# A change to a kernel

A Trainium2 kernel in raw Bass. Each change is traced through the code before it is run; then its result is given, and at the end why.

## The inputs

From the reference program:

~~~python
D_MODEL = 1024
BATCH = 1
SEQ = 256
DEPTH = 2
CTX_LEN = 256
GRID_W = 64
N_DIR = 2
N_BRANCH = 3
BRANCH_WIDTH = 512
RMS_EPS = 1e-6
NEG_INF = -1e30
RWKV_HEAD = 64
RWKV_HEADS = BRANCH_WIDTH // RWKV_HEAD
RWKV_DECAY_LORA = 64
RWKV_A_LORA = 64
RWKV_V_LORA = 32
RWKV_G_LORA = 128
RWKV_LNX_EPS = 64e-5
NA_HEAD = 64
NA_HEADS = BRANCH_WIDTH // NA_HEAD
NA_WIN_R = 8
NA_WIN_C = 16
NA_QC = 16
NA_BAND = NA_QC + NA_WIN_C
NA_NCB = GRID_W // NA_QC
MLSTM_HEADS = 4
MLSTM_DQK = 64
MLSTM_DV = BRANCH_WIDTH // MLSTM_HEADS
MLSTM_CHUNK = 64
GATE_CAP = 15.0
ROPE_ROT = MLSTM_DQK // 4
ROPE_BASE = 10000.0
N_EXPERTS = 64
TOP_K = 8
N_GROUPS = 8
TOPK_GROUPS = 4
D_EXPERT = 128
D_SHARED = 256
ROUTED_SCALE = 2.5
RWKV_COLS = 3 * BRANCH_WIDTH + N_DIR * RWKV_DECAY_LORA + N_DIR * RWKV_A_LORA + RWKV_G_LORA
NA_COLS = 3 * BRANCH_WIDTH
MLSTM_QK = MLSTM_HEADS * MLSTM_DQK
MLSTM_COLS = 2 * MLSTM_QK + 2 * BRANCH_WIDTH + 2 * N_DIR * MLSTM_HEADS
GATE_COLS = N_BRANCH * D_MODEL
~~~

The reference program's inputs, by name, type and shape:

~~~text
x: float32 [1, 256, 1024]
c: float32 [1, 1024]
ctx: float32 [1, 256, 1024]
c_ctx: float32 [1024]
w_ada: float32 [2, 1024, 6144]
b_ada: float32 [2, 6144]
norm1_g: float32 [2, 1024]
norm2_g: float32 [2, 1024]
w_in: float32 [2, 1024, 8080]
rw_mu: float32 [2, 1920]
rw_w0: float32 [2, 2, 512]
rw_w2: float32 [2, 2, 64, 512]
rw_a0: float32 [2, 2, 512]
rw_a2: float32 [2, 2, 64, 512]
rw_k_k: float32 [2, 512]
rw_k_a: float32 [2, 512]
rw_r_k: float32 [2, 8, 64]
rw_g2: float32 [2, 128, 512]
rw_lnx_g: float32 [2, 512]
rw_lnx_b: float32 [2, 512]
rw_v0: float32 [1, 512]
rw_v1: float32 [1, 512, 32]
rw_v2: float32 [1, 32, 512]
na_qn_g: float32 [2, 64]
na_kn_g: float32 [2, 64]
na_rpb: float32 [2, 8, 15, 31]
ml_i_bias: float32 [2, 2, 4]
ml_f_bias: float32 [2, 2, 4]
ml_norm_g: float32 [2, 512]
w_branch: float32 [2, 3, 512, 1024]
w_out: float32 [2, 1024, 1024]
moe_router: float32 [2, 1024, 64]
moe_bias: float32 [2, 64]
moe_w_gate: float32 [2, 64, 1024, 128]
moe_w_up: float32 [2, 64, 1024, 128]
moe_w_down: float32 [2, 64, 128, 1024]
sh_w_gate: float32 [2, 1024, 256]
sh_w_up: float32 [2, 1024, 256]
sh_w_down: float32 [2, 256, 1024]
~~~

## The kernel

This version passes the check below. Parts that the changes do not touch are left out, as marked.

~~~python
from contextlib import ExitStack
import numpy as np
import concourse.bass as bass
from concourse import mybir
F32 = mybir.dt.float32
U32 = mybir.dt.uint32
ALU = mybir.AluOpType
ACT = mybir.ActivationFunctionType
AX = mybir.AxisListType
P = 128
D = 1024
KD = D // P
# ... lines 13 to 17 left out
KC = C // P
GRID_W = 64
HD = 64
HEADS = C // HD
L = 64
# ... lines 23 to 43 left out
DECAY = float(np.exp(-0.5))
LEVELS = (1, 2, 4, 8, 16, 32)
R_T, K_T, V_T, WD_T, AD_T, GD_T, GATE_T = 0, 4, 8, 12, 13, 14, 15
NQ_T, NK_T, MQ_T, MK_T, MO_T = 0, 4, 8, 10, 12
PAR = {}
def _par_layout():
    at = 0
# ... lines 51 to 59 left out
    at = 0
# ... lines 61 to 72 left out
        at, n = CST[name]
# ... lines 74 to 76 left out
    half = np.arange(P) // HD
# ... lines 78 to 82 left out
    inv = (np.float32(10000.0) ** (-np.arange(16, dtype=np.float32) / np.float32(16))).astype(np.float32)
# ... lines 84 to 96 left out
        lev = []
# ... lines 98 to 117 left out
    def __init__(self, sem, base=0):
        self.sem = sem
        self.base = base
    def at(self, n):
        return self.base + n
    def advance(self, n):
        self.base += n
class Kit:
    def __init__(self, nc):
        self.nc, self.free, self.used, self.count = nc, [], [], 0
# ... lines 128 to 142 left out
    def cst(self, name, rows=P):
        at, n = CST[name]
        return self.cst_sb[0:rows, at:at + n]
    def par(self, l, name, rows=P):
        at, n = PAR[name]
# ... lines 148 to 153 left out
    at, g = {2: (1, "n1"), 3: (1, "n1"), 8: (4, "n2"), 9: (4, "n2")}[b]
    for s in range(2):
        last = dve.scalar_tensor_tensor(
            out=k.mod[:, l, s, b * 4:(b + 1) * 4], in0=k.mod[:, l, s, b * 4:(b + 1) * 4], scalar=1.0,
            in1=k.par(l, g)[:, b * 4 - at * KD:(b + 1) * 4 - at * KD], op0=ALU.add, op1=ALU.mult)
# ... lines 159 to 176 left out
        last = pe.matmul(out, k.gate_ring[:, v % k.slots, c], h[:, c], start=c == 0, stop=c == KD - 1)
# ... lines 178 to 204 left out
        psS = ctx.enter_context(nc.psum_tensor("start_ps", [P, 512], F32))
        ps = ctx.enter_context(nc.psum_tensor("mod_ps", [P, 2, 512], F32))
        psT = ctx.enter_context(nc.psum_tensor("modT_ps", [P, ADA_FIRST, 512], F32))
        blocks = [pr[:, 0:8].rearrange("p a t -> p (a t)").rearrange("p (k n) -> p k n", k=KD),
                  pr[:, 8:16].rearrange("p a t -> p (a t)").rearrange("p (k n) -> p k n", k=KD), ring[:, 0], ring[:, 1]]
# ... lines 210 to 251 left out
                    pe.transpose(psT[:, j, 0:P], row[:, j % 2], k.cst("ident")).then_inc(turned.sem, 1)
# ... lines 253 to 292 left out
        def sb(name, shape):
            return ctx.enter_context(nc.sbuf_tensor(f"rt_{name}{l}", shape, F32))
# ... lines 295 to 301 left out
        self.bank = self.psT[:].rearrange("p s (q c) n -> p (s q) (c n)", q=2)
# ... lines 303 to 314 left out
    M = len(segments) * E_ROUTED
# ... lines 316 to 322 left out
        ps = ctx.enter_context(nc.psum_tensor(f"norm_ps{l}", [P, 512], F32))
# ... lines 324 to 428 left out
        ps = ctx.enter_context(nc.psum_tensor(f"win_ps{l}", [P, NB, 512], F32))
        psA = ctx.enter_context(nc.psum_tensor(f"win_psA{l}", [P, 512], F32))
# ... lines 431 to 473 left out
                    pe.transpose(psT[:, 0:P], row[:, a % 2], k.cst("ident")).then_inc(ada_turned.sem, 1)
# ... lines 475 to 577 left out
def operands_of(name, a, left, b, right):
    return {"p1": (lambda: (a(0, 0), b(0, 0))), "p2": (lambda: (a(0, 1), b(1, 0))), "p3": (lambda: (left[:, 3], b(1, 1))),
            "p4": (lambda: (a(1, 1), right[:, 3])), "p5": (lambda: (left[:, 0], right[:, 0])),
            "p6": (lambda: (left[:, 1], right[:, 1])), "p7": (lambda: (left[:, 2], right[:, 2]))}[name]()
def stage_projection_by_seven(nc, k, l, h, pr, pn, vna, vml):
    NBLK, NB = 10, 8
# ... lines 584 to 599 left out
    first_of, pair_of, ends, bank = [], [], [], 0
# ... lines 601 to 604 left out
    copied, added = [], []
# ... lines 606 to 611 left out
        def sb(name, shape):
            return ctx.enter_context(nc.sbuf_tensor(f"win_{name}{l}", shape, F32))
        ps = ctx.enter_context(nc.psum_tensor(f"win_ps{l}", [P, NB, 512], F32))
# ... lines 615 to 754 left out
def stage_attention(nc, k, l, pn, vna, h1):
# ... lines 756 to 758 left out
    NU = len(units)
# ... lines 760 to 770 left out
    with ExitStack() as ctx:
        def sb(name, shape):
            return ctx.enter_context(nc.sbuf_tensor(f"na_{name}{l}", shape, F32))
# ... lines 774 to 787 left out
        psS = ctx.enter_context(nc.psum_tensor(f"na_psS{l}", [P, 4, 512], F32))
        psT = ctx.enter_context(nc.psum_tensor(f"na_psT{l}", [P, 2, 4, P], F32))
        psO = ctx.enter_context(nc.psum_tensor(f"na_psO{l}", [P, NO, 512], F32))
        if NF:
            psG = ctx.enter_context(nc.psum_tensor(f"na_psG{l}", [P, T - c0], F32))
# ... lines 793 to 795 left out
        with nc.Block(no_gpsimd_drain=True) as block:
# ... lines 797 to 859 left out
            def _(dve):
# ... lines 861 to 873 left out
                def scores_out(v):
# ... lines 875 to 878 left out
                    for e in range(2):
                        bank, scale = 2 * (v % 2) + e, rq[:, qt, 2 * hp + e:2 * hp + e + 1]
# ... lines 881 to 981 left out
def stage_mlstm(nc, k, l, pr, pn, vml, h1):
# ... lines 983 to 993 left out
    with ExitStack() as ctx:
        def sb(name, shape):
            return ctx.enter_context(nc.sbuf_tensor(f"ml_{name}{l}", shape, F32))
# ... lines 997 to 1020 left out
        psA = pp("psA", [P, 3, 512])
# ... lines 1022 to 1041 left out
        with nc.Block(no_gpsimd_drain=True) as block:
# ... lines 1043 to 1212 left out
            def _(pe):
# ... lines 1214 to 1226 left out
                for i in range(6):
                    src = g[:, i * P:(i + 1) * P] if i < 4 else gc[:, (i - 4) * P:(i - 3) * P]
# ... lines 1229 to 1286 left out
def stage_rwkv_features(nc, k, l, pr, pn, sg, aa, kk, ka, g, h):
# ... lines 1288 to 1299 left out
    NT = len(order)
    KS, VS = 3, 3 + KC
    FIRST = VS
    def first(t):
# ... lines 1304 to 1311 left out
    with ExitStack() as ctx:
        def sb(name, shape):
            return ctx.enter_context(nc.sbuf_tensor(f"rf_{name}{l}", shape, F32))
# ... lines 1315 to 1327 left out
        ps = ctx.enter_context(nc.psum_tensor(f"rf_ps{l}", [P, 4, 512], F32))
        psK = ctx.enter_context(nc.psum_tensor(f"rf_psK{l}", [P, 2, 512], F32))
        psG = ctx.enter_context(nc.psum_tensor(f"rf_psG{l}", [P, 2, 512], F32))
# ... lines 1331 to 1337 left out
        with nc.Block(no_gpsimd_drain=True) as block:
            @block.sync
            def _(sp):
# ... lines 1341 to 1346 left out
                else:
                    sp.wait_ge(shifted.sem, shifted.at(VS + KC))
                    sp.dma_start(k.d_vf, pr[:, V_T:V_T + KC]).then_inc(vf_moved.sem, 16)
# ... lines 1350 to 1359 left out
            def _(act):
# ... lines 1361 to 1385 left out
                act.activation(pr[:, GD_T, first(GD_T):T], pr[:, GD_T, first(GD_T):T], ACT.Sigmoid).then_inc(act_done.sem, 1)
# ... lines 1387 to 1403 left out
                for c in range(KC):
                    act.wait_ge(klogged.sem, klogged.at(c + 1))
                    act.activation(sq[:, c], sq[:, c], ACT.Exp, scale=-0.5).then_inc(kroot_done.sem, 1)
# ... lines 1407 to 1415 left out
            def _(dve):
# ... lines 1417 to 1445 left out
                def sums(n):
# ... lines 1447 to 1497 left out
            def _(pe):
# ... lines 1499 to 1512 left out
                for n, (kind, d, c) in enumerate(jobs):
# ... lines 1514 to 1523 left out
                    if kind in "wa":
                        src, wt = (pr[:, WD_T], w2) if kind == "w" else (pr[:, AD_T], a2)
# ... lines 1526 to 1530 left out
                    elif kind == "v1":
                        pe.wait_ge(shifted.sem, shifted.at(VS + KC))
                        for i in range(KC):
                            last = pe.matmul(ps[0:32, n % 4], v1[:, i], pr[:, V_T + i], start=i == 0, stop=i == KC - 1)
# ... lines 1535 to 1537 left out
                        last = pe.matmul(o, v2[:, c * P:(c + 1) * P], low[:], start=True, stop=True)
                    last.then_inc(lora_done.sem, 1)
                    fill(BEFORE * KD + sum(map(pieces, range(n))), pieces(n))
        for x, n in zip((w_in, mix_done, sum_done, own_done, shifted, act_done, lora_done, lora_out, vf_moved, kk_raw,
                         ksq_done, ksum_done, kclamped, klogged, kroot_done, kk_done, ka_done, saved),
                        (16, 1, NT, NT, NT, 2, len(jobs), G, 16, KC, KC, KC, KC, KC, KC, KC, KC, 32)):
# ... lines 1544 to 1553 stand in the diff
    NST = T // L
    NV = T // P
    late = l == DEPTH - 1
    outs = range(NCH if late else 0, NST)
    with ExitStack() as ctx:
        def sb(name, shape):
# ... lines 1560 to 1592 stand in the diff
            return seg * NCH + (i if d == 0 else NCH - 1 - i)
        def columns(d, n):
# ... lines 1595 to 1601 stand in the diff
        with nc.Block(no_gpsimd_drain=True) as block:
            @block.scalar
            def _(act):
                def exponentials(d, n):
                    if n:
# ... lines 1607 to 1668 stand in the diff
            def operands(eng, d, n):
                col = columns(d, n)
                w(eng, d, "exps", n)
                eng.tensor_tensor(bb[d][:], kk[:, :, col], aa[:, d, :, col], ALU.mult)
                eng.tensor_tensor(kd[d][:], ka[:, :, col], aa[:, d, :, col], ALU.mult)
                eng.drain()
                eng.tensor_tensor(kd[d][:], kd[d][:], pr[:, K_T:K_T + KC, col], ALU.add)
# ... lines 1676 to 1695 stand in the diff
                    f = j // NCH * NCH + max(j % NCH, NCH - 1 - j % NCH)
                    for d in range(2):
                        w(pool, d, "queries", f)
                    col = slice(j * L, (j + 1) * L)
                    both, key = aa[:, 0, :, col], pr[:, K_T:K_T + KC, col]
                    pool.tensor_tensor(both, both, aa[:, 1, :, col], ALU.add)
                    pool.drain()
                    pool.tensor_tensor(both, both, ka[:, :, col], ALU.mult)
                    pool.drain()
                    pool.tensor_tensor(both, both, key, ALU.add)
                    pool.drain()
                    pool.tensor_tensor(both, both, key, ALU.add)
# ... lines 1708 to 1712 left out
                for n in range(1, NST):
                    for d in range(2):
                        operands(pool, d, n)
                    for j in ready.get(n, ()):
                        if j in outs:
# ... lines 1718 to 1721 left out
            def _(dve):
                for d in range(2):
                    dve.memset(S[d][:], 0.0).then_inc(sem[d]["state"].sem, 1)
                    dve.memset(k.scratch[:, d:d + 1], 0.0).then_inc(sem[d]["yout"].sem, 1)
                dve.drain()
                def level_mask(d, m):
                    lev = k.cst(f"lev{d}").rearrange("p (m n) -> p m n", m=6)[:, m]
# ... lines 1729 to 1748 stand in the diff
                    w(dve, d, "mats", n)
                    kept = k.cst(f"mra{d}").unsqueeze(1).broadcast_to([P, KC, P]).bitcast(U32)
# ... lines 1751 to 1792 stand in the diff
                    step(n)
            @block.tensor
            def _(pe):
                heads = [(h, h // 2, (h % 2) * HD) for h in range(HEADS)]
                def values(j):
# ... lines 1798 to 1937 stand in the diff
        filled.advance(2)
def stage_rwkv_readout(nc, k, l, pr, bonus, g, y, h, late_gates):
    (y_sum, mean_ps, cen, sq_done, var_ps, logged, root_done, bon_ps, bon_out, scaled, affine, out_done, h_in) = k.signals(
        "ro_ysum", "ro_mean", "ro_centred", "ro_sq", "ro_var", "ro_log", "ro_root", "ro_bonus", "ro_bonus_out", "ro_scaled",
        "ro_affine", "ro_out", "ro_h_in")
    t0 = 0 if l == 0 else CTX
    N = T - t0
    def rows(d, c):
        return y[:, d, c, t0 // L:T // L, 0:L]
    def blocks(t):
        return t.rearrange("p (n l) -> p n l", l=L)
    with ExitStack() as ctx:
        def sb(name, n):
            return ctx.enter_context(nc.sbuf_tensor(f"ro_{name}{l}", [P, n, N], F32))
# ... lines 1952 to 1955 left out
        psV = ctx.enter_context(nc.psum_tensor(f"ro_psV{l}", [P, KC, 512], F32))
        psB = ctx.enter_context(nc.psum_tensor(f"ro_psB{l}", [P, 2, 512], F32))
        with nc.Block(no_gpsimd_drain=True) as block:
# ... lines 1959 to 1964 left out
            def _(dve):
                for c in range(KC):
                    dve.tensor_tensor(rows(0, c), rows(0, c), rows(1, c), ALU.add).then_inc(y_sum.sem, 1)
                for c in range(KC):
                    dve.wait_ge(mean_ps.sem, mean_ps.at(c + 1))
                    dve.scalar_tensor_tensor(out=rows(0, c), in0=blocks(psM[:, c % 2, 0:N]), scalar=-1.0 / HD,
                                             in1=rows(0, c), op0=ALU.mult, op1=ALU.add).then_inc(cen.sem, 1)
                for c in range(KC):
                    dve.wait_ge(bon_ps.sem, bon_ps.at(c + 1))
                    dve.tensor_tensor(t1[:, c], psB[:, c % 2, 0:N], pr[:, V_T + c, t0:T], ALU.mult).then_inc(bon_out.sem, 1)
                for c in range(KC):
                    dve.wait_ge(root_done.sem, root_done.at(c + 1))
                    dve.tensor_tensor(rows(0, c), rows(0, c), blocks(root[:, c]), ALU.mult).then_inc(scaled.sem, 1)
# ... lines 1978 to 1985 left out
            def _(act):
                for c in range(KC):
                    act.wait_ge(cen.sem, cen.at(c + 1))
                    act.activation(blocks(sq[:, c]), rows(0, c), ACT.Square).then_inc(sq_done.sem, 1)
# ... lines 1990 to 1993 left out
                for c in range(KC):
                    act.wait_ge(logged.sem, logged.at(c + 1))
                    act.activation(root[:, c], root[:, c], ACT.Exp, scale=-0.5).then_inc(root_done.sem, 1)
# ... lines 1997 to 2003 left out
            def _(pe):
# ... lines 2005 to 2017 left out
                for c in range(KC):
                    pe.wait_ge(sq_done.sem, sq_done.at(c + 1))
                    pe.matmul(psV[:, c, 0:N], k.cst("blk"), sq[:, c], start=True, stop=True).then_inc(var_ps.sem, 1)
# ... lines 2021 to 2030 left out
def stage_merge(nc, k, l, pr, pn, x, h, late_gates, t0, x_source):
# ... lines 2032 to 2036 left out
    NG, NB = 3 * KD, 3 * KC
# ... lines 2038 to 2041 left out
    with ExitStack() as ctx:
# ... lines 2043 to 2047 left out
        psG = ctx.enter_context(nc.psum_tensor(f"mg_psG{l}", [P, 3, 512], F32))
        psY = ctx.enter_context(nc.psum_tensor(f"mg_psY{l}", [P, 3, 512], F32))
# ... lines 2050 to 2163 left out
def stage_moe(nc, k, l, x, t0, gj, ring, h, rt, xg, more_y):
    N = T - t0
    NTT = N // P
    NE, GS = E_ROUTED, E_ROUTED // GROUPS
    NH, NP, NU, UNITS = expert_units(l)
# ... lines 2169 to 2182 left out
    with ExitStack() as ctx:
        def sb(name, shape, dt=F32):
            return ctx.enter_context(nc.sbuf_tensor(f"rt_{name}{l}", shape, dt))
# ... lines 2186 to 2192 left out
        tok = sb("tok", [P, NU], U32)
# ... lines 2194 to 2231 left out
        psT, bank = rt.psT, rt.bank
        psG = ctx.enter_context(nc.psum_tensor(f"xp_psG{l}", [P, 2, 512], F32))
        psY = ctx.enter_context(nc.psum_tensor(f"xp_psY{l}", [P, 2, 512], F32))
        psS = [bank[:, j, 0:2 * NE].rearrange("p (t e) -> p t e", e=NE) for j in range(NTT // 2)]
# ... lines 2236 to 2242 left out
        psU = (psG, psY)
# ... lines 2244 to 2262 left out
        with nc.Block(no_gpsimd_drain=True) as block:
# ... lines 2264 to 2337 left out
            def _(pe):
                for tt in range(NTT):
                    half = rt.halves[tt * P // CTX]
# ... lines 2341 to 2436 left out
                        pe.transpose(psG[:, u % 2, 2 * P:3 * P], a[:, u % 2], k.cst("ident")).then_inc(flipped.sem, 1)
# ... lines 2438 to 2574 left out
                dve.tensor_scalar(dg[:], k.cst("ident", NE)[:, 0:NE], key[0:NE], None, ALU.mult).then_inc(keyed.sem, 1)
# ... lines 2576 to 2699 left out
def stage_combine(nc, k, l, x, t0, gj, h=None, pr=None):
    N = T - t0
    NTT = N // P
# ... lines 2703 to 2709 left out
    diag_done, summed, mixed, turned, x_done, out_done = k.signals(
        "cb_diag", "cb_summed", "cb_mixed", "cb_turned", "cb_x", "cb_out")
# ... lines 2712 to 2729 left out
        ps = ctx.enter_context(nc.psum_tensor(f"cb_ps{l}", [P, 2, KD, P], F32))
# ... lines 2731 to 2812 left out
                        dve.tensor_scalar(diag[:, tt * NP + i], k.cst("ident"), gj[:, n:n + 1], None, ALU.mult
                                          ).then_inc(diag_done.sem, 1)
# ... lines 2815 to 2879 left out
def hybrid_backbone_kernel(nc, d):
# ... lines 2881 to 2890 left out
    with ExitStack() as top:
# ... lines 2892 to 2902 left out
        pn = keep("pn", [P, 16, T])
        x = pn[:, NK_T:NK_T + KD]
        gj = [keep(f"gj{l}", [P, (T if l < DEPTH - 1 else CTX) // P * TOP_K]) for l in range(DEPTH)]
        for l in range(DEPTH):
            t0 = 0 if l < DEPTH - 1 else CTX
            with ExitStack() as lay:
                pr = lay.enter_context(nc.sbuf_tensor(f"pr{l}", [P, 16, T], F32))
# ... lines 2910 to 2963 left out
    def wt(w, cols=None):
# ... lines 2965 to 2975 left out
    blocks = [r, kk, v, np.concatenate([lora, gt], -1), nq, nk_, np.concatenate([mq, mk], -1), mo, nv, mv]
# ... lines 2977 to 3036 left out
~~~

## The check

Each version is built for the chip and then run in the instruction-level simulator with its race detector on. The run must end, and the outputs must be finite and agree with the reference within bounds. A version can fail by a data race, a semaphore race, a deadlock, NaN or inf, wrong values, a read of memory that it has not written, or a refusal by the build. The simulator fills memory that was never written with NaN and refuses most reads of bytes that still belong to an earlier tile.

## Change 1, to the kernel above

~~~diff
--- before.py
+++ after.py
@@ -1544,10 +1544,10 @@
             x.advance(n)
         end_ahead(k, NF)
 def stage_rwkv_scan(nc, k, l, pr, pn, sg, aa, kk, ka, y, h):
-    names = ("exps", "feats", "queries", "mats", "turned", "masked", "tok", "xi", "nn", "first", "onto", "wtout", "inv", "r",
-             "rout", "u", "uout", "s", "rows", "yout", "state")
-    per_step = dict(exps=1, feats=1, queries=1, mats=1, turned=1, masked=1, tok=1, xi=6, nn=6, first=1, onto=1, wtout=5, inv=1,
-                    r=1, rout=1, u=1, uout=1, s=1, rows=1, yout=1, state=1)
+    names = ("exps", "feats", "queries", "mats", "masked", "seconds", "turned", "tok", "xi", "back", "nn", "evens", "odds",
+             "rstate", "r", "rout", "u", "uout", "ystate", "s", "rows", "yout", "state")
+    per_step = dict(exps=1, feats=1, queries=1, mats=1, masked=1, seconds=2, turned=1, tok=1, xi=6, back=6, nn=5, evens=6,
+                    odds=6, rstate=1, r=1, rout=1, u=1, uout=1, ystate=1, s=1, rows=1, yout=1, state=1)
     sem = [dict(zip(names, k.signals(*[f"scan{d}_{n}" for n in names]))) for d in range(2)]
     bonus_done, values_ps, values_out, filled = k.signals("scan_bonus", "scan_values_ps", "scan_values_out", "scan_filled")
     NCH = SEQ // L
@@ -1560,33 +1560,33 @@
             return [ctx.enter_context(nc.sbuf_tensor(f"sc_{name}{l}{d}", shape, F32)) for d in range(2)]
         bb = sb("bb", [P, KC, L])
         kd = sb("kd", [P, KC, L])
-        S2 = sb("S2", [P, KC, L])
-        ex = sb("ex", [P, 3, KC, L])
+        rise = sb("rise", [P, KC, L])
+        fall = [sb(f"fall{b}", [P, KC, L + 1]) for b in range(3)]
         ra = [sb("ra", [P, KC, 2, L]),
               [pn[:, NK_T + d].rearrange("p (c a n) -> p c a n", c=KC, a=2) for d in range(2)]]
         hat = [sb(f"hat{b}", [P, KC, 2, L]) for b in range(2)]
         room = h[:].rearrange("p c t -> p (c t)").rearrange("p (b d o c n) -> p b d o c n", b=2, d=2, o=2, c=KC)
         M = [[room[:, b, d] for d in range(2)] for b in range(2)]
-        NT = sb("NT", [P, KC, L])
-        XI = sb("XI", [P, KC, L])
-        X0 = ctx.enter_context(nc.sbuf_tensor(f"sc_X0{l}", [P, 2, KC, L], F32))
+        NT = [[pn[:, NK_T + 2 + 2 * b + d].rearrange("p (c o n) -> p c o n", c=KC, o=2) for d in range(2)] for b in range(2)]
+        XI = [pn[:, NK_T + 6, d * KC * L:(d + 1) * KC * L].rearrange("p (c n) -> p c n", c=KC) for d in range(2)]
+        X0 = ctx.enter_context(nc.sbuf_tensor(f"sc_X0{l}", [HD, 2, HEADS, L], F32))
         bk = sb("bk", [P, HEADS, L])
         uv = ctx.enter_context(nc.sbuf_tensor(f"sc_uv{l}", [P, NST, HEADS, L], F32))
         rhs = sb("rhsb", [P, KC, L])
         S = sb("S", [P, KC, L])
-        wl = [sb(f"wl{b}", [P, KC]) for b in range(3)]
         ps = [ctx.enter_context(nc.psum_tensor(f"sc_ps{l}{d}", [P, 4, 512], F32)) for d in range(2)]
         def half(d, bank, i):
             return ps[d][:, bank, i * 256:(i + 1) * 256].rearrange("p (c n) -> p c n", c=KC)
-        psA = [ps[d][:, 0:2].rearrange("p b (h n) -> p b h n", n=P) for d in range(2)]
         psW = [half(d, 0, 0) for d in range(2)]
-        psWT = [half(d, 1, 0) for d in range(2)]
-        psA2 = [half(d, 3, 1) for d in range(2)]
-        psV = [ps[d][:, 2].rearrange("p (c n) -> p c n", c=KC) for d in range(2)]
-        psBK = [[half(d, 2, o) for o in range(2)] for d in range(2)]
-        psR = [half(d, 3, 0) for d in range(2)]
+        psA2 = [ps[d][0:HD, 0].rearrange("p (h n) -> p h n", h=HEADS) for d in range(2)]
+        psWT = [ps[d][:, 1].rearrange("p (c o n) -> p c o n", c=KC, o=2) for d in range(2)]
+        psWT0 = [half(d, 1, 0) for d in range(2)]
+        psV = [ps[d][:, 1] for d in range(2)]
+        psA = [ps[d][:, 2:4].rearrange("p b (h n) -> p b h n", n=P) for d in range(2)]
+        psBK = [ps[d][:, 2] for d in range(2)]
         psU = [half(d, 2, 0) for d in range(2)]
         psS = [half(d, 2, 1) for d in range(2)]
+        psR = [half(d, 3, 0) for d in range(2)]
         psY = [half(d, 3, 0) for d in range(2)]
         def chunk(d, n):
             seg, i = n // NCH, n % NCH
@@ -1595,7 +1595,7 @@
             return slice(chunk(d, n) * L, (chunk(d, n) + 1) * L)
         def w(eng, d, name, n, count=1):
             s = sem[d][name]
-            eng.wait_ge(s.sem, s.at(count + (n - (outs.start if name == "rows" else 0)) * per_step[name]))
+            eng.wait_ge(s.sem, s.at(count + (n - (outs.start if name in ("rows", "ystate") else 0)) * per_step[name]))
         def y_read(n):
             return 1 + len(range(outs.start, max(n, outs.start)))
         eye = k.cst("eye").unsqueeze(1).broadcast_to([P, KC, L])
@@ -1607,62 +1607,76 @@
                         w(act, d, "feats", n - 1)
                         w(act, d, "queries", n - 1)
                     sums = sg[:, d, :, chunk(d, n)]
-                    incl, excl, total = sums[:, :, 1 - d:1 - d + L], sums[:, :, d:d + L], sums[:, :, L - d * L]
-                    act.activation(ex[d][:, 2], incl, ACT.Exp, scale=DECAY)
-                    act.activation(ex[d][:, 0], incl, ACT.Exp, scale=-DECAY)
-                    act.activation(ex[d][:, 1], excl, ACT.Exp, scale=-DECAY)
-                    act.activation(wl[n % 3][d][:], total, ACT.Exp, scale=-DECAY).then_inc(sem[d]["exps"].sem, 1)
+                    act.activation(rise[d][:], sums[:, :, 1 - d:1 - d + L], ACT.Exp, scale=DECAY)
+                    act.activation(fall[n % 3][d][:], sums, ACT.Exp, scale=-DECAY).then_inc(sem[d]["exps"].sem, 1)
                 def values(j):
                     act.wait_ge(values_ps.sem, values_ps.at(j + 1))
                     src = psV[j % 2]
                     for i, r in ((0, 0), (1, HD)):
                         at = uv[:, 2 * j + i]
-                        act.activation(at[HD:P, 0:HEADS:2], src[r:r + HD, :, 0:HD], ACT.Copy)
-                        last = act.activation(at[0:HD, 1:HEADS:2], src[r:r + HD, :, HD:P], ACT.Copy)
+                        last = act.activation(at[HD:P].rearrange("p h n -> p (h n)"), src[r:r + HD], ACT.Copy)
                     last.then_inc(values_out.sem, 1)
-                def copied(d, n, m):
-                    w(act, d, "nn", n, m + 1)
-                    act.activation(NT[d][:], psWT[d], ACT.Copy).then_inc(sem[d]["wtout"].sem, 1)
+                def evens(d, n, m):
+                    w(act, d, "back", n, m + 1)
+                    src = psWT0[d][0:HD] if m == 0 else psWT[d][0:HD, :, 0]
+                    act.activation(NT[m % 2][d][0:HD, :, 0], src, ACT.Copy).then_inc(sem[d]["evens"].sem, 1)
+                def odds(d, n, m):
+                    w(act, d, "back", n, m + 1)
+                    src = psWT0[d][HD:P] if m == 0 else psWT[d][0:HD, :, 1]
+                    act.activation(NT[m % 2][d][HD:P, :, 1], src, ACT.Copy).then_inc(sem[d]["odds"].sem, 1)
                 def token_major(d, n):
                     w(act, d, "turned", n)
-                    for o in range(2):
-                        last = act.activation(bk[d][:, o:HEADS:2], psBK[d][o], ACT.Copy)
-                    last.then_inc(sem[d]["tok"].sem, 1)
+                    act.activation(bk[d][:].rearrange("p h n -> p (h n)"), psBK[d], ACT.Copy).then_inc(sem[d]["tok"].sem, 1)
                 def right_side(d, n):
                     w(act, d, "r", n)
                     act.activation(rhs[d][:], psR[d], ACT.Copy, scale=0.5).then_inc(sem[d]["rout"].sem, 1)
                 def step(n):
                     for m in range(1, 5):
-                        for d in range(2):
-                            copied(d, n, m)
-                            if n == 0 and m == 1:
-                                exponentials(d, 1)
-                            if m == 2:
-                                right_side(d, n)
-                            if m == 4:
-                                token_major(d, n)
+                        evens(0, n, m)
+                        odds(0, n, m)
+                        if m == 2:
+                            token_major(0, n)
+                        if m == 4:
+                            right_side(1, n)
+                        if n == 0 and m == 1:
+                            exponentials(0, 1)
+                            exponentials(1, 1)
+                        if m % 2:
+                            evens(1, n, m)
+                            odds(1, n, m)
+                        if m == 2:
+                            token_major(1, n)
+                        if m == 3:
+                            right_side(0, n)
                     if n + 2 < NST:
                         exponentials(0, n + 2)
+                    evens(0, n, 5)
+                    odds(0, n, 5)
+                    evens(1, n, 5)
+                    odds(1, n, 5)
                     for d in range(2):
                         at = uv[:, chunk(d, n)]
                         w(act, d, "u", n)
                         act.activation(at[0:HD, 0:HEADS:2], psU[d][0:HD], ACT.Copy)
-                        act.activation(at[HD:P, 1:HEADS:2], psU[d][HD:P], ACT.Copy).then_inc(sem[d]["uout"].sem, 1)
+                        act.activation(at[0:HD, 1:HEADS:2], psU[d][HD:P], ACT.Copy).then_inc(sem[d]["uout"].sem, 1)
+                    if n + 1 < NST:
+                        evens(0, n + 1, 0)
+                        odds(0, n + 1, 0)
+                        evens(1, n + 1, 0)
                     if n + 2 < NST:
                         exponentials(1, n + 2)
-                    for d in range(2):
-                        if n in outs:
+                    if n in outs:
+                        for d in range(2):
                             w(act, d, "rows", n)
                             act.activation(y[:, d, :, chunk(d, n), 0:L], psY[d], ACT.Copy
                                            ).then_inc(sem[d]["yout"].sem, 1)
-                        if n + 1 < NST:
-                            copied(d, n + 1, 0)
                 for d in range(2):
                     exponentials(d, 0)
                 for j in range(NV):
                     values(j)
-                for d in range(2):
-                    copied(d, 0, 0)
+                evens(0, 0, 0)
+                odds(0, 0, 0)
+                evens(1, 0, 0)
                 for n in range(NST):
                     step(n)
                 act.wait_ge(bonus_done.sem, bonus_done.at(1))
@@ -1676,20 +1690,22 @@
                 eng.drain()
                 if n > 1:
                     w(eng, d, "turned", n - 2)
-                eng.tensor_tensor(hat[n % 2][d][:, :, 0], bb[d][:], ex[d][:, 2], ALU.mult)
-                eng.tensor_tensor(hat[n % 2][d][:, :, 1], kd[d][:], ex[d][:, 2], ALU.mult
+                eng.tensor_tensor(hat[n % 2][d][:, :, 0], bb[d][:], rise[d][:], ALU.mult)
+                eng.tensor_tensor(hat[n % 2][d][:, :, 1], kd[d][:], rise[d][:], ALU.mult
                                   ).then_inc(sem[d]["feats"].sem, 1)
             @block.gpsimd
             def _(pool):
+                blocks = pn[:, NK_T + 2:NK_T + 6]
+                pool.memset(blocks, 0.0)
                 for b in range(2):
                     pool.memset(room[:, b], 0.0)
                     if b == 0:
                         for d in range(2):
-                            pool.tensor_copy(X0[:, d], eye)
+                            pool.tensor_copy(X0[:, d], k.cst("eye", HD).unsqueeze(1).broadcast_to([HD, HEADS, L]))
                     pool.drain()
-                    for o, r in ((0, 0), (1, HD)):
+                    for o in range(2):
                         for d in range(2):
-                            pool.tensor_copy(room[r:r + HD, b, d, o, :, L:P], eye[r:r + HD])
+                            pool.tensor_copy(room[0:HD, b, d, o, :, L:P], eye[0:HD])
                     pool.drain()
                     pool.memset(k.scratch[:, 2 + b:3 + b], 0.0).then_inc(filled.sem, 1)
                 def bonus(j):
@@ -1729,20 +1745,26 @@
                     return lev.unsqueeze(1).broadcast_to([P, KC, L])
                 def rows_query(d, n):
                     w(dve, d, "exps", n)
-                    dve.tensor_tensor(ra[n % 2][d][:, :, 0], pr[:, R_T:R_T + KC, columns(d, n)], ex[d][:, 0], ALU.mult)
+                    dve.tensor_tensor(ra[n % 2][d][:, :, 0], pr[:, R_T:R_T + KC, columns(d, n)], fall[n % 3][d][:, :, 1 - d:1 - d + L],
+                                      ALU.mult)
                 def key_query(d, n):
                     dve.scalar_tensor_tensor(out=ra[n % 2][d][:, :, 1], in0=kk[:, :, columns(d, n)], scalar=-1.0,
-                                             in1=ex[d][:, 1], op0=ALU.mult, op1=ALU.mult
+                                             in1=fall[n % 3][d][:, :, d:d + L], op0=ALU.mult, op1=ALU.mult
                                              ).then_inc(sem[d]["queries"].sem, 1)
                 def first_factor(d, n):
-                    w(dve, d, "mats", n)
-                    dve.copy_predicated(X0[:, d], level_mask(d, 0).bitcast(U32), psA2[d]).then_inc(sem[d]["xi"].sem, 1)
+                    w(dve, d, "seconds", n, 2)
+                    first = k.cst(f"lev{d}", HD)[:, 0:L].unsqueeze(1).broadcast_to([HD, HEADS, L])
+                    dve.copy_predicated(X0[:, d], first.bitcast(U32), psA2[d]).then_inc(sem[d]["xi"].sem, 1)
                 def factor(d, n, m):
                     w(dve, d, "nn", n, m)
                     dve.tensor_tensor(XI[d][:], psW[d], level_mask(d, m), ALU.mult).then_inc(sem[d]["xi"].sem, 1)
-                def inverse(d, n):
-                    w(dve, d, "nn", n, 6)
-                    dve.tensor_tensor(NT[d][:], psWT[d], eye, ALU.add).then_inc(sem[d]["inv"].sem, 1)
+                def odds_of_first(d, n):
+                    w(dve, d, "back", n)
+                    dve.tensor_copy(NT[0][d][HD:P, :, 1], psWT0[d][HD:P]).then_inc(sem[d]["odds"].sem, 1)
+                def both(d, n, m):
+                    w(dve, d, "back", n, m + 1)
+                    dve.tensor_copy(NT[m % 2][d][0:HD, :, 0], psWT[d][0:HD, :, 0]).then_inc(sem[d]["evens"].sem, 1)
+                    dve.tensor_copy(NT[m % 2][d][HD:P, :, 1], psWT[d][0:HD, :, 1]).then_inc(sem[d]["odds"].sem, 1)
                 def masks(d, n):
                     if n < 2:
                         dve.wait_ge(filled.sem, filled.at(n + 1))
@@ -1751,42 +1773,41 @@
                     for o in range(2):
                         last = dve.copy_predicated(M[n % 2][d][:, o], kept, psA[d][:, o])
                     last.then_inc(sem[d]["masked"].sem, 1)
-                def add_products(d, n):
+                def decay(d, n):
                     w(dve, d, "s", n)
-                    dve.tensor_tensor(S2[d][:], S[d][:], psS[d], ALU.add)
-                def decay(d, n):
-                    if n in outs:
-                        w(dve, d, "rows", n)
-                    dve.tensor_tensor(S[d][:], S2[d][:], wl[n % 3][d][:].unsqueeze(2).broadcast_to([P, KC, L]),
+                    total = fall[n % 3][d][:, :, L - d * L]
+                    dve.tensor_tensor(S[d][:], psS[d], total.unsqueeze(2).broadcast_to([P, KC, L]),
                                       ALU.mult).then_inc(sem[d]["state"].sem, 1)
                 def step(n):
+                    more = n + 1 < NST
                     for m in range(1, 5):
-                        for d in range(2):
-                            factor(d, n, m + 1)
-                        if n + 1 < NST:
+                        factor(0, n, m + 1)
+                        if m % 2 == 0:
+                            both(1, n, m)
+                        factor(1, n, m + 1)
+                        if more:
                             (rows_query if m % 2 else key_query)((m - 1) // 2, n + 1)
-                    for d in range(2):
-                        inverse(d, n)
-                    if n + 1 < NST:
+                    if more:
+                        masks(0, n + 1)
+                    if more:
+                        masks(1, n + 1)
                         for d in range(2):
                             first_factor(d, n + 1)
-                            masks(d, n + 1)
-                    for d in range(2):
-                        add_products(d, n)
-                    dve.drain()
-                    for d in range(2):
-                        decay(d, n)
-                        if n + 1 < NST:
+                        odds_of_first(1, n + 1)
+                        for d in range(2):
                             factor(d, n + 1, 1)
-                    dve.drain()
+                        for d in range(2):
+                            decay(d, n)
+                        dve.drain()
                 for d in range(2):
                     rows_query(d, 0)
                     key_query(d, 0)
                     operands(dve, d, 0)
                 dve.wait_ge(filled.sem, filled.at(1))
                 for d in range(2):
+                    masks(d, 0)
                     first_factor(d, 0)
-                    masks(d, 0)
+                odds_of_first(1, 0)
                 for d in range(2):
                     factor(d, 0, 1)
                 for n in range(NST):
@@ -1798,140 +1819,151 @@
                     if j >= 2:
                         pe.wait_ge(values_out.sem, values_out.at(j - 1))
                     for hp in range(KC):
-                        last = pe.transpose(psV[j % 2][:, hp], pr[:, V_T + hp, j * P:(j + 1) * P], k.cst("ident"))
+                        last = pe.transpose(psV[j % 2][:, hp * P:(hp + 1) * P], pr[:, V_T + hp, j * P:(j + 1) * P], k.cst("ident"))
                     last.then_inc(values_ps.sem, 1)
                 def matrices(d, n):
                     w(pe, d, "queries", n)
                     w(pe, d, "feats", n)
                     if n:
-                        w(pe, d, "inv", n - 1)
+                        w(pe, d, "tok", n - 1)
                         w(pe, d, "rout", n - 1)
                     for h, hp, r in heads:
-                        o = h % 2
-                        for a, q in enumerate((r, HD - r)):
-                            pe.matmul(psA[d][q:q + HD, o, hp], hat[n % 2][d][r:r + HD, hp, a],
-                                      ra[n % 2][d][r:r + HD, hp].rearrange("p a n -> p (a n)"), start=True, stop=True)
+                        last = pe.matmul(psA[d][:, h % 2, hp], hat[n % 2][d][r:r + HD, hp].rearrange("p a n -> p (a n)"),
+                                         ra[n % 2][d][r:r + HD, hp].rearrange("p a n -> p (a n)"), start=True, stop=True)
+                    last.then_inc(sem[d]["mats"].sem, 1)
+                def second_matrices(d, n, o):
+                    if o:
+                        w(pe, d, "seconds", n)
+                    r = o * HD
+                    for hp in range(KC):
+                        last = pe.matmul(psA2[d][:, 2 * hp + o], ra[n % 2][d][r:r + HD, hp, 1], hat[n % 2][d][r:r + HD, hp, 0],
+                                         start=True, stop=True)
+                    last.then_inc(sem[d]["seconds"].sem, 1)
+                def first_level(d, n):
+                    w(pe, d, "xi", n)
+                    w(pe, d, "masked", n)
+                    if n:
+                        w(pe, d, "evens", n - 1, 6)
+                        w(pe, d, "odds", n - 1, 6)
+                    else:
+                        pe.wait_ge(values_out.sem, values_out.at(NV))
                     for h, hp, r in heads:
-                        last = pe.matmul(psA2[d][r:r + HD, hp], ra[n % 2][d][r:r + HD, hp, 1], hat[n % 2][d][r:r + HD, hp, 0],
+                        last = pe.matmul(psWT0[d][r:r + HD, hp], X0[:, d, h], M[n % 2][d][0:HD, h % 2, hp, L:P],
                                          start=True, stop=True)
-                    last.then_inc(sem[d]["mats"].sem, 1)
-                def level(n, m):
-                    for d in range(2):
-                        w(pe, d, "xi", n, m + 1)
-                        if m:
-                            w(pe, d, "wtout", n, m)
-                        else:
-                            w(pe, d, "masked", n)
-                    def place(d, r, m):
-                        return HD - r if d and m % 2 else r
-                    def operands_of(d, hp, r):
-                        at = place(d, r, m)
-                        wt = M[n % 2][d][at:at + HD, r // HD, hp, L:P] if m == 0 else NT[d][at:at + HD, hp]
-                        x = X0[at:at + HD, d, hp] if m == 0 else XI[d][at:at + HD, hp]
-                        return place(d, r, m + 1), wt, x
+                    last.then_inc(sem[d]["back"].sem, 1)
+                    for h, hp, r in heads:
+                        last = pe.matmul(psW[d][r:r + HD, hp], M[n % 2][d][0:HD, h % 2, hp, L:P], X0[:, d, h],
+                                         start=True, stop=True)
+                    last.then_inc(sem[d]["nn"].sem, 1)
+                def level(d, n, m):
+                    w(pe, d, "xi", n, m + 1)
+                    w(pe, d, "evens", n, m)
+                    w(pe, d, "odds", n, m)
+                    if m == 5 and n + 1 < NST:
+                        second_matrices(d, n + 1, 0)
+                    wt = NT[(m - 1) % 2][d]
                     for hp in range(KC):
-                        if m < 5:
-                            for d in range(2):
-                                for r in (0, HD):
-                                    to, wt, x = operands_of(d, hp, r)
-                                    pe.matmul(psW[d][to:to + HD, hp], wt, x, start=True, stop=True)
-                        for d in range(2):
-                            for r in (0, HD):
-                                to, wt, x = operands_of(d, hp, r)
-                                last = pe.matmul(psWT[d][to:to + HD, hp], x, wt, start=True, stop=True)
-                            if hp == KC - 1:
-                                last.then_inc(sem[d]["nn"].sem, 1)
-                def between(d, n, m):
-                    if m == 1:
-                        w(pe, d, "state", n)
-                        pe.wait_ge(sem[d]["yout"].sem, sem[d]["yout"].at(y_read(n)))
-                        for h, hp, r in heads:
-                            last = pe.matmul(psR[d][r:r + HD, hp], ra[n % 2][d][r:r + HD, hp, 1], S[d][r:r + HD, hp],
-                                             start=hp == 0, stop=False)
-                        last.then_inc(sem[d]["onto"].sem, 1)
-                    elif m == 2:
-                        w(pe, d, "onto", n)
-                        if n == 0:
-                            pe.wait_ge(values_out.sem, values_out.at(NV))
-                        for h, hp, r in heads:
-                            q = HD - r
-                            last = pe.matmul(psR[d][r:r + HD, hp], M[n % 2][d][q:q + HD, h % 2, hp, L:P],
-                                             uv[q:q + HD, chunk(d, n), h], start=False, stop=hp == KC - 1)
-                        last.then_inc(sem[d]["r"].sem, 1)
-                    elif m == 3:
-                        if d:
-                            w(pe, 0, "first", n)
+                        last = pe.matmul(psWT[d][0:HD, hp], XI[d][:, hp], wt[:, hp], start=True, stop=True)
+                    last.then_inc(sem[d]["back"].sem, 1)
+                    if m < 5:
                         for hp in range(KC):
-                            for o, e in ((0, d), (1, 1 - d)):
-                                r = o * HD
-                                for a, q in enumerate((r, HD - r)):
-                                    last = pe.matmul(psBK[e][o][q:q + HD, hp], hat[n % 2][e][r:r + HD, hp, a],
-                                                     k.cst("ident")[r:r + HD, r:r + HD], start=True, stop=True)
-                                if d and hp == KC - 1:
-                                    last.then_inc(sem[e]["turned"].sem, 1)
-                        if d == 0:
-                            last.then_inc(sem[0]["first"].sem, 1)
-                def corrections(d, n):
-                    w(pe, d, "rout", n)
-                    w(pe, d, "inv", n)
-                    w(pe, d, "tok", n)
+                            last = pe.matmul(psW[d][:, hp], wt[:, hp], XI[d][:, hp], start=True, stop=True)
+                        last.then_inc(sem[d]["nn"].sem, 1)
+                def token_major(d, n):
+                    w(pe, d, "state", n)
+                    for hp in range(KC):
+                        last = pe.transpose(psBK[d][:, hp * P:(hp + 1) * P],
+                                            hat[n % 2][d][:, hp].rearrange("p a n -> p (a n)"), k.cst("ident"))
+                    last.then_inc(sem[d]["turned"].sem, 1)
+                def side_of_state(d, n):
+                    w(pe, d, "state", n)
+                    pe.wait_ge(sem[d]["yout"].sem, sem[d]["yout"].at(y_read(n)))
                     for h, hp, r in heads:
-                        last = pe.matmul(psU[d][r:r + HD, hp], NT[d][r:r + HD, hp], rhs[d][r:r + HD, hp],
-                                         start=True, stop=True)
-                    last.then_inc(sem[d]["u"].sem, 1)
-                def state_product(d, n):
-                    w(pe, d, "uout", n)
+                        last = pe.matmul(psR[d][r:r + HD, hp], ra[n % 2][d][r:r + HD, hp, 1], S[d][r:r + HD, hp],
+                                         start=hp == 0, stop=False)
+                    last.then_inc(sem[d]["rstate"].sem, 1)
+                def side_of_values(d, n):
+                    w(pe, d, "rstate", n)
                     for h, hp, r in heads:
-                        last = pe.matmul(psS[d][r:r + HD, hp], bk[d][:, h], uv[:, chunk(d, n), h], start=True, stop=True)
-                    last.then_inc(sem[d]["s"].sem, 1)
-                def rows_of_chunk(d, n):
-                    if n in outs:
-                        if n + 1 < NST:
-                            w(pe, d, "xi", n + 1)
-                        for h, hp, r in heads:
-                            pe.matmul(psY[d][r:r + HD, hp], uv[:, chunk(d, n), h], M[n % 2][d][:, h % 2, hp, 0:L],
-                                      start=hp == 0, stop=False)
+                        last = pe.matmul(psR[d][r:r + HD, hp], M[n % 2][d][HD:P, h % 2, hp, L:P],
+                                         uv[HD:P, chunk(d, n), h], start=False, stop=hp == KC - 1)
+                    last.then_inc(sem[d]["r"].sem, 1)
                 def rows_of_state(d, n):
                     if n in outs:
                         for h, hp, r in heads:
                             last = pe.matmul(psY[d][r:r + HD, hp], S[d][r:r + HD, hp], ra[n % 2][d][r:r + HD, hp, 0],
+                                             start=hp == 0, stop=False)
+                        last.then_inc(sem[d]["ystate"].sem, 1)
+                def corrections(d, n):
+                    w(pe, d, "rout", n)
+                    if n + 1 < NST:
+                        w(pe, d, "masked", n + 1)
+                    else:
+                        w(pe, d, "tok", n)
+                    rows_of_state(d, n)
+                    w(pe, d, "evens", n, 6)
+                    w(pe, d, "odds", n, 6)
+                    pe.matmul(psU[d], k.cst("ident"), rhs[d][:], start=True, stop=False)
+                    for hp in range(KC):
+                        last = pe.matmul(psU[d][:, hp], NT[1][d][:, hp], rhs[d][:, hp], start=False, stop=hp == KC - 1)
+                    last.then_inc(sem[d]["u"].sem, 1)
+                def state_product(d, n):
+                    w(pe, d, "uout", n)
+                    if n + 1 < NST:
+                        pe.matmul(psS[d], k.cst("ident"), S[d][:], start=True, stop=False)
+                        for h, hp, r in heads:
+                            last = pe.matmul(psS[d][r:r + HD, hp], bk[d][:, h], uv[:, chunk(d, n), h],
+                                             start=False, stop=hp == KC - 1)
+                        last.then_inc(sem[d]["s"].sem, 1)
+                    if n in outs:
+                        w(pe, d, "ystate", n)
+                        for h, hp, r in heads:
+                            last = pe.matmul(psY[d][r:r + HD, hp], uv[:, chunk(d, n), h], M[n % 2][d][:, h % 2, hp, 0:L],
                                              start=False, stop=hp == KC - 1)
                         last.then_inc(sem[d]["rows"].sem, 1)
                 def step(n):
-                    for m in range(1, 6):
-                        level(n, m)
+                    for m in range(1, 5):
                         for d in range(2):
-                            between(d, n, m)
+                            level(d, n, m)
+                            if m == 1:
+                                token_major(d, n)
+                            elif m == 2:
+                                side_of_state(d, n)
+                            elif m == 3:
+                                side_of_values(d, n)
+                            elif n + 1 < NST:
+                                matrices(d, n + 1)
                     for d in range(2):
+                        level(d, n, 5)
                         if n + 1 < NST:
-                            matrices(d, n + 1)
+                            second_matrices(d, n + 1, 1)
+                    for d in range(2):
                         corrections(d, n)
+                    if n + 1 < NST:
+                        for d in range(2):
+                            first_level(d, n + 1)
                     for d in range(2):
                         state_product(d, n)
-                        rows_of_chunk(d, n)
-                    if n + 1 < NST:
-                        level(n + 1, 0)
-                    for d in range(2):
-                        rows_of_state(d, n)
-                values(0)
-                values(1)
+                for j in range(NV):
+                    values(j)
                 for d in range(2):
                     matrices(d, 0)
-                values(2)
-                values(3)
-                level(0, 0)
+                    for o in range(2):
+                        second_matrices(d, 0, o)
+                for d in range(2):
+                    first_level(d, 0)
                 for n in range(NST):
                     step(n)
         for d in range(2):
             for n in names:
                 if n == "yout":
                     sem[d][n].advance(y_read(NST))
-                elif n == "first":
-                    sem[d][n].advance(NST * (d == 0))
-                elif n == "rows":
+                elif n in ("rows", "ystate"):
                     sem[d][n].advance(len(outs))
+                elif n == "s":
+                    sem[d][n].advance(NST - 1)
                 else:
-                    sem[d][n].advance(per_step[n] * NST + (n == "state"))
+                    sem[d][n].advance(per_step[n] * NST)
         bonus_done.advance(1)
         values_ps.advance(NV)
         values_out.advance(NV)
~~~

### Trace

1. Hunks in order.
- Names: `seconds`, `back`, `evens`, `odds`, `rstate`, `ystate` come in; `first`, `onto`, `wtout`, `inv` go.
- Buffers: `rise` and `fall` replace `ex` and `wl`; `NT` moves to pn tiles 6..9 and `XI` to tile 10; `X0` becomes [64,2,8,64]. PSUM: bank 0 psW/psA2, bank 1 psWT/psV, bank 2 psBK/psU/psS, bank 3 psR/psY, with psA over banks 2 and 3.
- `w` treats `ystate` like `rows`.
- ACT: evens/odds copies, new order. Operands: `rise`. Pool: blocks zeroed, eyes moved.
- DVE: `both`, `odds_of_first`, `decay` without S2.
- PE: block-diagonal levels, identity matmuls for psU and psS. Advances follow.

2. SBUF per partition. Removed: S2 2048, ex 6144, NT 2048, XI 2048, X0 2048, wl 96, in all 14432 bytes. Added: rise 2048, fall 6·1040 = 6240, X0 4096, in all 12384. It shrinks. One NT view is 4·2·64 = 512 columns, one pn tile; both XI halves fill tile 10.

3. Do pn tiles 6..10 still hold live data? They cover part of NK and part of MQ/MK. `x = pn[:, NK_T:NK_T+KD]` claims tiles 4..11 later, so branch outputs cannot easily live there. The stage order and any gate storage in these tiles are left out. No printed line contradicts the reuse.

4. Who zeroes the unused NT blocks? `pool.memset(blocks, 0.0)`, then `pool.drain()`, then `filled`. DVE waits `filled.at(1)` before `masks(d, 0)`, and first_level waits `masked`, so both ACT copies and PE reads follow the zeros. X0 is filled before the same increment.

5. Algebra. hat's two halves give M=128, so psA rows 0:64 are the bb part and 64:128 the kd part for every head. U goes to `at[0:HD]`, V to `at[HD:P]`, and the transpose gives bk in the same row order. Eyes sit in rows 0:64 for both `o`. The level product XI.T @ wt yields even heads in o=0 and odd heads in o=1, because the other blocks are zero; wt.T @ XI gives psW rows (o n). The old `+ eye` becomes `ident @ rhs`. The old S2 sum becomes `ident @ S`. These agree.

6. fall indices: d=0 incl 1..64, excl 0..63, total 64; d=1 incl 0..63, excl 1..64, total 0. All 65 columns are written from `sums`, whose columns 0..64 the old code already read. That its last dimension is exactly 65 is in an unprinted line.

7. fall ring. `exponentials(0, n+2)` overwrites slot (n-1)%3, which decay(n-1) reads. ACT has by then passed `right_side`, which waits `r`, behind `rstate`, behind `state` at 1+n, raised by decay(n-1). Closed for both d. rise is held by `feats` n-1.

8. Row tiles in one bank. The Trainium skill's PSUM page calls for different row tiles not to write one bank × quadrant together. psA puts row tile 0 in bank 2 and 64 in bank 3. psA2 uses row tile o·64 in bank 0; `w(pe, d, "seconds", n)` separates o=0 from o=1. psR from state writes quadrants matching r; values all come from row tile 64 after `rstate`. psY has K=128 after `ystate`. first_level uses only row tile 0. Closed.

9. Bank 0. second_matrices(n+1,0) comes after `xi` count 6 in level 5, so factor 5 has read psW. first_level waits `xi` 1 of n+1, so psA2 has been read. Bank 1: level m waits evens and odds m; first_level waits 6 of n-1, or all `values_out`. At m=0, d=1, ACT reads psWT0[0:64] while DVE reads psWT0[64:128]; could that collide? Same bank but different quadrants, which the PSUM page measured clean.

10. Bank 2. psBK(n) waits `state`, which implies psU(n-1) and psS(n-1) were read. psA(n+1) waits `tok`. psU waits `masked` n+1, or `tok` on the last step. psS waits `uout`. Bank 3: psR waits y_read(n); psA waits `rout`; psY waits `masked` or follows `rout`. psS's start clears bits of the finished psU only. psY's group stays open while only banks 0..2 are written.

11. NT pair. level m reads NT[(m-1)%2]; copy m writes NT[m%2] after `back` m+1, so level m-1, the previous reader, has finished. Copy 5 lands in NT[1], which corrections read after count 6. XI is rewritten after `nn`, attached to the last matmul that reads it or, after level 5, to a later matmul of first_level.

12. evens[1] and odds[1] have increments from ACT and DVE: can they meet one wait? Copy 2 on DVE waits `back` 3, and level 2 issues only after evens and odds count 2. `odds_of_first` of n+1 waits first_level, which waits 6 of n. Each increment is ordered behind the previous. Closed.

13. Deadlock, n=0: PE does values, matrices, seconds, first_level. DVE `masks`, `first_factor` for both d precede `odds_of_first`. ACT at m=1 does exponentials(·,1) after copies of level(0,0,1), whose xi 2 is already issued by DVE; rows_query(0,1) then unblocks.
Middle step m=4: PE matrices(0) needs `rout` 0, issued by ACT in m=3; matrices(1) needs right_side(1), after evens(0,n,4), whose level precedes it. level(1,n,5) needs `both(1,n,4)`, whose level(1,n,4) needs ACT copy 3. corrections need copy 5, issued before `u` waits. first_level precedes state_product, and ACT's uout precedes its m=0 copies. DVE reaches decay after odds_of_first and factor 1. No cycle.

14. Last step n=7: no `more`, no decay or s; state totals 7+1 = 8, s = 7. xi 6, nn 5, back 6, seconds 2, evens/odds 6 per step match. ystate and rows advance by len(outs).

15. Other WARs: uv chunks of the two directions differ at every n (0/3, 1/2, 2/1, 3/0), and rewrites wait a later `u`. ra(n+1) is written after `nn` 2 of step n, beyond rows_of_state(n-1). M(n+1) waits `mats` n+1. bk and rhs are guarded by later PE increments. S is overwritten after `s`, behind all its readers.

16. Legality: the wt operand is [128,2,64] unflattened as lhsT, with stride-one contents and 128 columns, within the array limit. The Trainium skill does not say how a builder treats such a shape. ACT and DVE shift rows 0:64 to 64:128, both tile boundaries.

17. Weighing: the riskiest new accesses are pn tiles 6..10, supported only indirectly by the `x` view, and the mixed-engine counts, closed by the waits in `level`. No fault is found in the printed lines; the forecast is a pass.

Verdict before the run: it passes the check (chance of passing: 77 in 100).

### Result

The version passed the check. It also gave the right result on a Trainium2 chip.

## Why change 1 passed

A near version failed with a data race:

~~~text
PsumBankConflict: PSUM bank conflict (core 0): Activation READ(sc_ps01) and the earlier DVE READ(sc_ps01) both use PSUM bank 5, partitions 0-31, and nothing orders them: the earlier instruction is DVE instruction #748 and engine Activation is only synchronized with DVE instructions through #746.
Prior Instruction I-4487 : DVE TensorCopy wait:S[scan1_back_136]>=2 out=[dt.float32@pn_set+528960:[[8192, 64], [128, 4], [1, 64]]] in=[dt.float32@sc_ps01_set+576:[[2048, 64], [128, 4], [1, 64]]]  update:S[scan1_odds_139]++1
[cut]
~~~

From that version to this one (the hunks that bear on the fault; one other is left out):

~~~diff
--- before.py
+++ after.py
@@ -1642,5 +1642,7 @@
                             exponentials(0, 1)
                             exponentials(1, 1)
-                        evens(1, n, m)
+                        if m % 2:
+                            evens(1, n, m)
+                            odds(1, n, m)
                         if m == 2:
                             token_major(1, n)
@@ -1652,4 +1654,5 @@
                     odds(0, n, 5)
                     evens(1, n, 5)
+                    odds(1, n, 5)
                     for d in range(2):
                         at = uv[:, chunk(d, n)]
@@ -1756,8 +1759,11 @@
                     w(dve, d, "nn", n, m)
                     dve.tensor_tensor(XI[d][:], psW[d], level_mask(d, m), ALU.mult).then_inc(sem[d]["xi"].sem, 1)
-                def odds(d, n, m):
+                def odds_of_first(d, n):
+                    w(dve, d, "back", n)
+                    dve.tensor_copy(NT[0][d][HD:P, :, 1], psWT0[d][HD:P]).then_inc(sem[d]["odds"].sem, 1)
+                def both(d, n, m):
                     w(dve, d, "back", n, m + 1)
-                    src = psWT0[d][HD:P] if m == 0 else psWT[d][0:HD, :, 1]
-                    dve.tensor_copy(NT[m % 2][d][HD:P, :, 1], src).then_inc(sem[d]["odds"].sem, 1)
+                    dve.tensor_copy(NT[m % 2][d][0:HD, :, 0], psWT[d][0:HD, :, 0]).then_inc(sem[d]["evens"].sem, 1)
+                    dve.tensor_copy(NT[m % 2][d][HD:P, :, 1], psWT[d][0:HD, :, 1]).then_inc(sem[d]["odds"].sem, 1)
                 def masks(d, n):
                     if n < 2:
@@ -1777,5 +1783,6 @@
                     for m in range(1, 5):
                         factor(0, n, m + 1)
-                        odds(1, n, m)
+                        if m % 2 == 0:
+                            both(1, n, m)
                         factor(1, n, m + 1)
                         if more:
@@ -1783,10 +1790,9 @@
                     if more:
                         masks(0, n + 1)
-                    odds(1, n, 5)
                     if more:
                         masks(1, n + 1)
                         for d in range(2):
                             first_factor(d, n + 1)
-                        odds(1, n + 1, 0)
+                        odds_of_first(1, n + 1)
                         for d in range(2):
                             factor(d, n + 1, 1)
~~~

The easiest place to break is PSUM bank 1 of direction 1, where two engines could drain one product. For m ≥ 1, `psWT[d][0:HD, :, 0]` and `psWT[d][0:HD, :, 1]` lie in the same bank and on the same partitions 0-63; only their columns differ.

The near version gave the first to ACT through `evens(1, n, m)` and the second to DVE through `odds(1, n, m)`. Both waited on the same `back` count and not on each other. The message names the DVE TensorCopy waiting `scan1_back_136` >= 2, reading `sc_ps01` from element 576 over 64 partitions: bank 1, the columns of `psWT[d][0:HD, :, 1]`, m = 1 of n = 0. The Activation's own line is cut; it is likely `evens(1, 0, 1)`.

This version keeps both halves on one engine: `if m % 2:` on ACT, with m = 5 there too, and `both` on DVE for m = 2 and 4. `level` waits `evens` and `odds` before it overwrites the bank, which also orders one engine's turn before the other's. At m = 0 the engines still share the bank, but ACT reads `psWT0[d][0:HD]` and DVE `psWT0[d][HD:P]`, different quadrants.

The rule is in the message and in the Trainium skill's PSUM page: two engines, reads included, may not use one bank × quadrant unordered.

The trace in hindsight. The forecast was right. Step 9 came nearest: it tested ACT against DVE in bank 1 at m = 0 and closed it by quadrants, and it gave the `level` waits. It never said that for m ≥ 1 both halves share partitions 0-63, so that only having one engine per m keeps them apart; step 12 tested the split for semaphore counts alone. The reasons therefore cover the main risk only in part. Step 3 (what pn tiles 6..10 still hold) and step 6 (65 columns in `sums`) rested partly on left-out lines, and step 16 on unknown builder behaviour; the build, simulator and chip results settle them for this version.

To carry over. When the evacuation of one PSUM product is split between ScalarE and VectorE, compare bank and 32-partition quadrant rather than columns, for every form that the product's view takes: here m = 0 is split by partitions and m ≥ 1 by columns.
